# A change to a kernel

A Trainium2 kernel in Tile. Each change is traced through the code before it is run; then its result is given, and at the end why.

## The inputs

From the reference program:

~~~python
D_MODEL = 1024
BATCH = 1
SEQ = 1024
DEPTH = 1
N_HEADS_A = 4
HEAD_DIM_A = 64
W_A = N_HEADS_A * 2 * HEAD_DIM_A
N_HEADS_B = 4
HEAD_DIM_B = D_MODEL // 8
W_B = N_HEADS_B * HEAD_DIM_B
CONV_W = 4
Q_BLOCK = 128
MLSTM_CHUNK = 64
EPS = 1e-6
N_IN = 4 * W_A + 5 * W_B + 2 * N_HEADS_B + 2 * D_MODEL
kernel_name = "hybrid_diffattn_mlstm_gated_merge"
_drawn_inputs = setup_inputs
def setup_inputs(seed: int = 0) -> dict:
    key = jax.random.key(seed)
    ks = jax.random.split(key, 14)
    nrm = jax.random.normal
    x = nrm(ks[0], (BATCH, SEQ, D_MODEL), jnp.float32)
    norm_pre = 1.0 + 0.05 * nrm(ks[1], (DEPTH, D_MODEL), jnp.float32)
    norm_post = 1.0 + 0.05 * nrm(ks[2], (DEPTH, D_MODEL), jnp.float32)
    w_in = nrm(ks[3], (DEPTH, D_MODEL, N_IN), jnp.float32) * D_MODEL ** -0.5
    b_i = 0.1 * nrm(ks[4], (DEPTH, N_HEADS_B), jnp.float32)
    b_f = jnp.linspace(3.0, 6.0, N_HEADS_B, dtype=jnp.float32)[None, :] + 0.01 * nrm(ks[5], (DEPTH, N_HEADS_B), jnp.float32)
    b_if = jnp.concatenate([b_i, b_f], axis=-1)
    conv_qk = nrm(ks[6], (DEPTH, CONV_W, 2 * W_B), jnp.float32) * CONV_W ** -0.5
    lambda_qk = 0.1 * nrm(ks[7], (DEPTH, 4, HEAD_DIM_A), jnp.float32)
    norm_a = 1.0 + 0.05 * nrm(ks[8], (DEPTH, W_A), jnp.float32)
    norm_b = 1.0 + 0.05 * nrm(ks[9], (DEPTH, W_B), jnp.float32)
    w_a = nrm(ks[10], (DEPTH, W_A, D_MODEL), jnp.float32) * W_A ** -0.5
    w_b = nrm(ks[11], (DEPTH, W_B, D_MODEL), jnp.float32) * W_B ** -0.5
    w_out = nrm(ks[12], (DEPTH, D_MODEL, D_MODEL), jnp.float32) * D_MODEL ** -0.5
    return {"x": x, "norm_pre": norm_pre, "norm_post": norm_post, "w_in": w_in,
            "b_if": b_if, "conv_qk": conv_qk, "lambda_qk": lambda_qk,
            "norm_a": norm_a, "norm_b": norm_b, "w_a": w_a, "w_b": w_b, "w_out": w_out}
def setup_inputs(seed=0):
    import zlib
    import numpy as np
    out = dict(_drawn_inputs(seed))
    spreads = {}
    factors = {}
    for name, (base, spread) in spreads.items():
        noise = np.random.default_rng([zlib.crc32(name.encode()), seed]).standard_normal(out[name].shape)
        drawn = base * np.exp(spread * noise) if base else spread * noise
        out[name] = __import__('jax').numpy.asarray(drawn.astype(out[name].dtype))
    for name, factor in factors.items():
        out[name] = (out[name] * factor).astype(out[name].dtype)
    return out
~~~

## The kernel

This version passes the check below. Parts that the changes do not touch are left out, as marked.

~~~python
import math
from contextlib import ExitStack
import concourse.bass as bass
import concourse.tile as tile
from concourse import mybir
from concourse._compat import with_exitstack
# ... lines 7 to 12 stand in the diff
DRAM = bass.MemoryType.DRAM
P = 128
S = 1024
D = 1024
KT = D // P
NT = S // P
EPS = 1e-6
LAM_INIT = 0.8 - 0.6 * math.exp(-0.3 * 0)
NEG = -1.0e30
QA, KA, VA, ZA = 0, 512, 1024, 1536
QB, KB, VB, OB, ZB = 2048, 2560, 3072, 3584, 4096
GATES, GA, GB = 4608, 4616, 5640
NG = 8
CW = 264
@with_exitstack
def kernel_body(
    ctx: ExitStack,
    tc: tile.TileContext,
    x: bass.AP,
    norm_pre: bass.AP,
    norm_post: bass.AP,
    w_in: bass.AP,
    b_if: bass.AP,
    conv_qk: bass.AP,
    lambda_qk: bass.AP,
    norm_a: bass.AP,
    norm_b: bass.AP,
    w_a: bass.AP,
    w_b: bass.AP,
    w_out: bass.AP,
    out: bass.AP,
):
# ... lines 45 to 54 stand in the diff
    ps_m = ctx.enter_context(tc.tile_pool(name="ps_m", bufs=3, space=PSUM))
    w_in_v = w_in[0].rearrange("(k p) n -> p k n", p=P)
    w_a_v = w_a[0].rearrange("(k p) n -> p k n", p=P)
    w_b_v = w_b[0].rearrange("(k p) n -> p k n", p=P)
    w_out_v = w_out[0].rearrange("(k p) n -> p k n", p=P)
    def acc(name):
# ... lines 61 to 73 stand in the diff
    def load_cols(name, view, c0, nk=KT):
        return load_split(
            name, [P, nk, P], [(lambda r: r, view[:, :, c0 : c0 + P])]
# ... lines 77 to 89 stand in the diff
        ks = slice(half * 4, half * 4 + 4)
# ... lines 91 to 115 stand in the diff
    bif = cp.tile([P, NG], F32, name="bif")
    nc.sync.dma_start(bif, b_if[0].partition_broadcast(P))
    nc.sync.dma_start(
        lqk, lambda_qk[0].rearrange("a b -> (a b)").partition_broadcast(P)
    )
    mhalf = cp.tile([P, 8], F32, name="mhalf")
    nc.gpsimd.memset(mhalf, -0.5)
    ones = cp.tile([P, P], F32, name="ones")
    nc.gpsimd.memset(ones, 1.0)
    tri = cp.tile([P, P], F32, name="tri")
    nc.gpsimd.affine_select(
        out=tri, in_=ones, pattern=[[1, P]], compare_op=ALU.is_ge, fill=0.0,
        base=0, channel_multiplier=-1,
    )
    mask = cp.tile([P, P], F32, name="mask")
    nc.gpsimd.memset(mask, 0.0)
    nc.gpsimd.affine_select(
        out=mask, in_=mask, pattern=[[1, P]], compare_op=ALU.is_ge, fill=NEG,
        base=0, channel_multiplier=-1,
# ... lines 135 to 148 stand in the diff
                nc.tensor.transpose(
                    out=pt[:, j * P : (j + 1) * P],
# ... lines 151 to 202 stand in the diff
    nc.vector.tensor_scalar(cols[:, 0:32], pc[:, 0:32], 0.5, None, ALU.mult)
    nc.vector.tensor_scalar(cols[:, 32:36], pc[:, 32:36], 0.5 * (1.0 - LAM_INIT), None, ALU.mult)
    nc.vector.tensor_scalar(cols[:, 36:40], pc[:, 36:40], 0.5, None, ALU.mult)
    lam_s = cp.tile([P, 4], F32, name="lam_s")
    neglam = cp.tile([P, 1], F32, name="neglam")
    for i in range(2):
        nc.vector.tensor_tensor_reduce(
            out=lj, in0=lqk[:, i * 128 : i * 128 + 64], in1=lqk[:, i * 128 + 64 : i * 128 + 128],
            scale=1.0, scalar=0.0, op0=ALU.mult, op1=ALU.add, accum_out=lam_s[:, i : i + 1],
        )
    nc.scalar.activation(lam_s[:, 2:4], lam_s[:, 0:2], AF.Exp)
    nc.vector.tensor_sub(neglam, lam_s[:, 3:4], lam_s[:, 2:3])
    nc.vector.tensor_scalar(neglam, neglam, -LAM_INIT, None, ALU.add)
    ig = gt[:, 0:4, :].rearrange("p h c -> p (h c)")
# ... lines 217 to 223 stand in the diff
    nc.scalar.activation(lf, ga_w, AF.Ln)
    nc.vector.tensor_scalar(ga_c, ga_w, -1.0, None, ALU.add)
    nc.vector.tensor_sub(ga_c, ga_y, ga_c)
    nc.vector.tensor_add(lf, lf, ga_c)
    nc.vector.scalar_tensor_tensor(out=lf, in0=fg, scalar=0.0, in1=lf, op0=ALU.min, op1=ALU.subtract)
    pb = misc("gcum")
    nc.tensor.matmul(pb[:, 0:32], tri, lf, start=True, stop=True)
    nc.tensor.matmul(pb[:, 32:64], ones, lf, start=True, stop=True)
    bb = g32("bb", 64)
    nc.vector.tensor_copy(bb, pb[:, 0:64])
    b_c, bL = bb[:, 0:32], bb[:, 32:64]
    u_c = g32("u_c")
    nc.vector.tensor_sub(u_c, ig, b_c)
    pu = misc("uT")
    nc.tensor.transpose(out=pu[0:32, 0:P], in_=u_c, identity=ident)
    nc.vector.tensor_copy(uT, pu[0:32, 0:P])
    nc.vector.tensor_tensor_scan(
        out=muT[:, 0:P], data0=uT, data1=uT, initial=-3.0e38, op0=ALU.max, op1=ALU.max
    )
    nc.vector.tensor_copy(muT[:, P : 2 * P], muT[:, P - 1 : P].to_broadcast([32, P]))
    pm = misc("mu")
    nc.tensor.transpose(out=pm[:, 0:32], in_=muT[:, 0:P], identity=ident[0:32, 0:32])
    nc.tensor.matmul(pm[:, 32:64], muT[:, P : 2 * P], ident[0:32, 0:32], start=True, stop=True)
    mend, mprev, bLmu = g32("mend"), g32("mprev"), g32("bLmu")
    nc.vector.tensor_add(bLmu, bL, pm[:, 32:64])
    for h in range(4):
        hs = slice(h * 8, h * 8 + 8)
        nc.vector.tensor_tensor_scan(
            out=mend[:, hs], data0=bL[:, hs], data1=bLmu[:, hs], initial=0.0,
            op0=ALU.add, op1=ALU.max,
# ... lines 254 to 258 left out
    gw = g32("gw", 64)
    gexp = g32("gexp", 96)
    g_c, wi_c = gw[:, 0:32], gw[:, 32:64]
    em_c, wk_c, dec_c = gexp[:, 0:32], gexp[:, 32:64], gexp[:, 64:96]
    nc.vector.tensor_tensor(g_c, mprev, pm[:, 0:32], ALU.max)
    nc.vector.tensor_sub(wi_c, mprev, g_c)
    nc.scalar.activation(wi_c, wi_c, AF.Exp)
    nc.vector.scalar_tensor_tensor(out=em_c, in0=b_c, scalar=-1.0, in1=g_c, op0=ALU.mult, op1=ALU.subtract)
    nc.vector.tensor_sub(dec_c, bL, mend)
    nc.vector.tensor_add(wk_c, u_c, dec_c)
    nc.vector.tensor_add(dec_c, dec_c, mprev)
    nc.scalar.activation(gexp, gexp, AF.Exp)
    nc.vector.tensor_scalar(wk_c, wk_c, P ** -0.5, None, ALU.mult)
    pg = misc("gwT")
    nc.tensor.transpose(out=pg[0:64, 0:P], in_=gw, identity=ident)
# ... lines 274 to 337 stand in the diff
        for i, pad in enumerate(pads):
            blk = h + 4 * i
            cv = tp.tile([P, S], F32, tag="CD"[i], name=f"cv{i}_{h}")
            nc.vector.tensor_scalar(cv, pad[:, 0:S], cols[:, blk : blk + 1], None, ALU.mult)
            for t in range(1, 4):
                nc.vector.scalar_tensor_tensor(
                    out=cv, in0=pad[:, t : t + S], scalar=cols[:, t * 8 + blk : t * 8 + blk + 1],
                    in1=cv, op0=ALU.mult, op1=ALU.add,
                )
            th = tp.tile([P, S], F32, tag="E", name=f"th{i}_{h}")
            nc.scalar.activation(th, cv, AF.Tanh)
            nc.vector.scalar_tensor_tensor(
                out=cv, in0=th, scalar=1.0, in1=cv, op0=ALU.add, op1=ALU.mult
            )
            qk.append(cv)
        qc, kc = qk
        dt_ = tp.tile([P, NT, P], F32, tag="F", name=f"dt_{h}")
# ... lines 355 to 358 left out
        qi = tp.tile([P, S], F32, tag="G", name=f"qi_{h}")
# ... lines 360 to 362 left out
        nc.vector.tensor_sub(dt_, mask.unsqueeze(1).to_broadcast([P, NT, P]), dt_)
        nc.gpsimd.tensor_mul(qi, qi, qc)
        raw = tp.tile([P, NT, P + 1], F32, tag="H", name=f"raw_{h}")
        stb = sp.tile([P, 4, NT], F32, tag="stb", name=f"stb_{h}")
        cn = None
        v_h, so_h = vb[h // 2], so[h // 2]
        for c in range(NT):
            hc = h * 8 + c
            cs = slice(c * P, (c + 1) * P)
            nc.scalar.activation(dt_[:, c], dt_[:, c], AF.Exp, bias=u_c[:, hc : hc + 1])
            pst = misc("sT")
            nc.tensor.matmul(pst[:, 0:P], kc[:, cs], qc[:, cs], start=True, stop=True)
            sm = sp.tile([P, P], F32, tag="sm", name="sm")
            nc.vector.scalar_tensor_tensor(
                out=sm, in0=pst[:, 0:P], scalar=P ** -0.5, in1=dt_[:, c], op0=ALU.mult, op1=ALU.mult
            )
            pn = misc("num")
# ... lines 380 to 382 left out
            nc.vector.scalar_tensor_tensor(
                out=raw[:, c], in0=so_h[:, c, h % 2, :], scalar=1.0, in1=pn[:, 0 : P + 1],
                op0=ALU.add, op1=ALU.mult,
            )
            junk = sp.tile([P, P], F32, tag="junk", name="junk")
            nc.scalar.activation(junk, raw[:, c, 0:P], AF.Square, accum_out=stb[:, 1, c : c + 1])
            if c < NT - 1:
                pk = misc("kT")
                nc.tensor.transpose(out=pk[:, 0:P], in_=kc[:, cs], identity=ident)
                kw = sp.tile([P, P], F32, tag="kw", name="kw")
                nc.scalar.activation(kw, pk[:, 0:P], AF.Copy, scale=wk_c[:, hc : hc + 1])
                pu_ = misc("upd")
                nc.tensor.matmul(pu_[:, 0 : P + 1], kw, v_h[:, c, h % 2, :], start=True, stop=True)
                cn_new = sp.tile([P, P + 1], F32, tag="cn", name="cn")
                if c == 0:
                    nc.vector.tensor_copy(cn_new, pu_[:, 0 : P + 1])
                else:
                    nc.vector.scalar_tensor_tensor(
                        out=cn_new, in0=cn, scalar=dec_c[:, hc : hc + 1], in1=pu_[:, 0 : P + 1],
                        op0=ALU.mult, op1=ALU.add,
                    )
                cn = cn_new
        hs = slice(h * 8, h * 8 + 8)
        den = raw[:, :, P]
        ss, dd, rr = (stb[:, i, :] for i in range(1, 4))
        nc.vector.scalar_tensor_tensor(
            out=dd, in0=den, scalar=-1.0, in1=em_c[:, hs], op0=ALU.mult, op1=ALU.max
        )
        nc.vector.tensor_tensor(dd, dd, den, ALU.max)
        nc.vector.scalar_tensor_tensor(
            out=dd, in0=dd, scalar=4.0 * EPS, in1=dd, op0=ALU.mult, op1=ALU.mult
        )
        nc.vector.scalar_tensor_tensor(
            out=ss, in0=ss, scalar=1.0 / P, in1=dd, op0=ALU.mult, op1=ALU.add
        )
        nc.gpsimd.tensor_tensor(rr, ss, mhalf, ALU.pow)
        yt = tp.tile([P, S], F32, tag="N", name=f"yb_{h}")
        return finish_head(raw[:, :, 0:P], rr, cols[:, 36 + h : 37 + h], yt)
    def finish_head(raw, rr, ncol, yt):
        for hf in range(2):
            cs = slice(hf * 4, hf * 4 + 4)
            nc.vector.tensor_mul(
                raw[:, cs], raw[:, cs], rr[:, cs].unsqueeze(2).to_broadcast([P, 4, P])
            )
        return raw, rr, ncol, yt
    def build_gm():
        gm = tp.tile([P, S], F32, tag="L", name="gm")
        nc.gpsimd.iota(gm, pattern=[[-1, S]], base=S - P, channel_multiplier=1,
                       allow_small_or_imprecise_dtypes=True)
        nc.gpsimd.tensor_scalar(gm, gm, -2.0, 0.0, ALU.mult, ALU.add)
        nc.gpsimd.affine_select(
            out=gm, in_=gm, pattern=[[-1, S]], compare_op=ALU.is_ge, fill=-1.0e32,
            base=S - P, channel_multiplier=1,
# ... lines 436 to 461 stand in the diff
            nk = (i + 1) * P
            st = sp.tile([P, 4], F32, tag="ast", name="ast")
            prob = []
            ls = [sth[:, c, i : i + 1] for c in range(2)]
            for c in range(2):
                pss = ps_s.tile([P, S], F32, tag="S", name="S")
                for n0 in range(0, nk, 512):
                    n1 = min(nk, n0 + 512)
# ... lines 470 to 476 stand in the diff
                    scale=-0.125, scalar=3.0e38, op0=ALU.add, op1=ALU.min, accum_out=nm,
                )
                nc.scalar.activation(pr[:, :nk], pr[:, :nk], AF.Exp, bias=nm, scale=-1.0, accum_out=ls[c])
                prob.append(pr)
            nc.vector.reciprocal(st[:, 2:3], ls[1])
            nc.vector.scalar_tensor_tensor(
                out=st[:, 3:4], in0=ls[0], scalar=st[:, 2:3], in1=neglam, op0=ALU.mult, op1=ALU.mult
            )
            nc.vector.scalar_tensor_tensor(
                out=prob[0][:, :nk], in0=prob[1][:, :nk], scalar=st[:, 3:4], in1=prob[0][:, :nk],
                op0=ALU.mult, op1=ALU.add,
            )
            pT = tp.tile([P, NT, P], F32, tag="K", name="pT")
            for j0 in range(0, i + 1, 4):
                j1 = min(i + 1, j0 + 4)
                pt = misc("pT")
                for j in range(j0, j1):
                    nc.tensor.transpose(
                        out=pt[:, (j - j0) * P : (j - j0 + 1) * P],
                        in_=prob[0][:, j * P : (j + 1) * P], identity=ident,
                    )
                nc.scalar.copy(
                    pT[:, j0:j1], pt[:, 0 : (j1 - j0) * P].rearrange("p (j t) -> p j t", t=P)
                )
            pv = misc("pv")
            for j in range(i + 1):
                nc.tensor.matmul(
                    pv[:, 0:P], pT[:, j], va[h // 2][:, j, h % 2, :], start=(j == 0), stop=(j == i)
                )
            nc.scalar.activation(raw[:, i], pv[:, 0:P], AF.Square, accum_out=sth[:, 2, i : i + 1])
            nc.scalar.copy(raw[:, i], pv[:, 0:P])
        l0, ss, dd, rr = sth[:, 0, :], sth[:, 2, :], sth[:, 3, :], sth[:, 4, :]
        nc.vector.scalar_tensor_tensor(out=dd, in0=l0, scalar=EPS, in1=l0, op0=ALU.mult, op1=ALU.mult)
        nc.vector.scalar_tensor_tensor(
            out=ss, in0=ss, scalar=1.0 / P, in1=dd, op0=ALU.mult, op1=ALU.add
# ... lines 512 to 570 stand in the diff
                    f"{name}w{d}", [P, 4, 256],
# ... lines 572 to 579 stand in the diff
                ps = acc("mrg")
                for kt in range(4):
                    y_hi, y_lo = ys[kt]
                    for j, (a, b) in enumerate(((wh, y_hi), (wh, y_lo), (wl, y_hi))):
                        nc.tensor.matmul(
                            ps, a[:, kt, dc], b[:, hs],
                            start=(kt == 0 and j == 0), stop=(kt == 3 and j == 2),
                        )
                nc.vector.scalar_tensor_tensor(
                    out=tg[:, hs], in0=tg[:, hs], scalar=1.0, in1=ps, op0=ALU.add, op1=ALU.mult
# ... lines 590 to 610 stand in the diff
    ssq = cp.tile([P, NT, 4], F32, name="ssq")
    for cc in range(4):
        c0 = cc * 256
        halves = [
            load_split(
                f"o{cc}_{k}", [P, 4, 256],
                [(lambda r: r, w_out_v[:, k * 4 : k * 4 + 4, c0 : c0 + 256])],
            )
            for k in range(2)
        ]
        for tt in range(NT):
            ts_ = slice(tt * P, (tt + 1) * P)
# ... lines 623 to 631 stand in the diff
            nc.scalar.activation(
                junk[:, 0:256], ps[:, 0:256], AF.Square, scale=D ** -0.5,
                accum_out=ssq[:, tt, cc : cc + 1],
            )
            orr = orow[tt // 2][:, tt % 2, :]
            nc.vector.tensor_mul(orr[:, c0 : c0 + 256], ps[:, 0:256], npost[:, c0 : c0 + 256])
            if cc == 0:
                nc.gpsimd.tensor_scalar(
                    ssq[:, tt, 0:1], ssq[:, tt, 0:1], 1.0, 4.0 * EPS, ALU.mult, ALU.add
                )
            else:
                nc.gpsimd.tensor_add(ssq[:, tt, 0:1], ssq[:, tt, 0:1], ssq[:, tt, cc : cc + 1])
# ... lines 644 to 650 stand in the diff
                    nc.vector.scalar_tensor_tensor(
                        out=orr[:, ns], in0=orr[:, ns], scalar=st[:, 2:3], in1=xr[:, ns],
                        op0=ALU.mult, op1=ALU.add,
                    )
                    nc.sync.dma_start(out[0, ts_, ns], orr[:, ns])
_INS = ["x", "norm_pre", "norm_post", "w_in", "b_if", "conv_qk", "lambda_qk",
        "norm_a", "norm_b", "w_a", "w_b", "w_out"]
_OUTS = [((1, S, D), "float32")]
def kernel(**inputs):
    import numpy as _np
    import concourse.bacc as _bacc
    import concourse.tile as _tile
    from concourse import mybir as _mybir
    from concourse.bass_utils import run_bass_kernel_spmd as _run
    nc = _bacc.Bacc("TRN2", target_bir_lowering=False, num_devices=1)
    arrays, args = {}, []
    for name in _INS:
        a = _np.ascontiguousarray(inputs[name])
        arrays[f"in_{name}_dram"] = a
        args.append(nc.dram_tensor(f"in_{name}_dram", a.shape, _mybir.dt.from_np(a.dtype), kind="ExternalInput").ap())
    for i, (shape, dtype) in enumerate(_OUTS):
        dt = _mybir.dt.from_np(_np.dtype(dtype))
        args.append(nc.dram_tensor(f"out_{i}_dram", shape, dt, kind="ExternalOutput").ap())
# ... lines 674 to 677 left out
~~~

## The check

Each version is built for the chip and then run in the instruction-level simulator with its race detector on. The run must end, and the outputs must be finite and agree with the reference within bounds. A version can fail by a data race, a semaphore race, a deadlock, NaN or inf, wrong values, a read of memory that it has not written, or a refusal by the build. The simulator fills memory that was never written with NaN and refuses most reads of bytes that still belong to an earlier tile. Tile gives a tile its slot at its first write; tiles of one tag take their slots in the order in which the code first writes them, while other ready work may be reordered; a deadlock over slots is found when the kernel is built.

## Change 1, to the kernel above

~~~diff
--- before.py
+++ after.py
@@ -7,6 +7,7 @@
 from concourse.masks import make_identity
 F32 = mybir.dt.float32
 F32R = mybir.dt.float32r
+BF16 = mybir.dt.bfloat16
 AF = mybir.ActivationFunctionType
 ALU = mybir.AluOpType
 PSUM = bass.MemoryType.PSUM
@@ -45,10 +46,7 @@
     nc = tc.nc
     cp = ctx.enter_context(tc.tile_pool(name="cp", bufs=1))
     hp = ctx.enter_context(tc.tile_pool(name="hp", bufs=1))
-    wp = ctx.enter_context(tc.tile_pool(name="wp", bufs=3))
-    pp = ctx.enter_context(tc.tile_pool(name="pp", bufs=4))
-    tp = ctx.enter_context(tc.tile_pool(name="tp", bufs=1))
-    sp = ctx.enter_context(tc.tile_pool(name="sp", bufs=2))
+    wp = ctx.enter_context(tc.tile_pool(name="wp", bufs=8))
     dp = ctx.enter_context(tc.tile_pool(name="dp", bufs=1, space=DRAM))
     ps_acc = ctx.enter_context(tc.tile_pool(name="ps_acc", bufs=3, space=PSUM))
     ps_s = ctx.enter_context(tc.tile_pool(name="ps_s", bufs=1, space=PSUM))
@@ -61,13 +59,15 @@
         return ps_acc.tile([P, 512], F32, tag="acc", name=name)
     def misc(name):
         return ps_m.tile([P, 512], F32, tag="m", name=name)
-    def load_split(name, shape, parts, pool=None, tags=("wh", "wl"), bufs=3):
-        pool = wp if pool is None else pool
+    def load_raw(name, shape, parts):
         raw = wp.tile(shape, F32, tag="raw", name=f"raw_{name}", bufs=2)
         for dst, src in parts:
             nc.sync.dma_start(dst(raw), src)
-        hi = pool.tile(shape, F32R, tag=tags[0], name=f"wh_{name}", bufs=bufs)
-        lo = pool.tile(shape, F32R, tag=tags[1], name=f"wl_{name}", bufs=bufs)
+        return raw
+    def load_split(name, shape, parts):
+        raw = load_raw(name, shape, parts)
+        hi = wp.tile(shape, F32R, tag="w", name=f"wh_{name}")
+        lo = wp.tile(shape, F32R, tag="w", name=f"wl_{name}")
         nc.scalar.copy(hi, raw)
         nc.vector.tensor_sub(lo, raw, hi.bitcast(F32))
         return hi, lo
@@ -77,13 +77,26 @@
         )
     ident = cp.tile([P, P], F32, name="ident")
     make_identity(nc, ident)
-    hh = hp.tile([P, KT, S], F32R, tag="hh", name="hh")
-    hl = hp.tile([P, KT, S], F32R, tag="hl", name="hl")
-    x_tags = ("I", "I", "J", "H")
+    hblk = [
+        tuple(hp.tile([P, 4, 512], F32R, tag=f"h{n}{p}", name=f"h{n}{p}") for p in "hl")
+        for n in range(4)
+    ]
+    def hview(kt, part, tsl):
+        half, off = divmod(tsl.start, 512)
+        return hblk[half * 2 + kt // 4][part][:, kt % 4, off : off + tsl.stop - tsl.start]
+    pa_ctx = ExitStack()
+    pa = pa_ctx.enter_context(tc.tile_pool(name="pa", bufs=1))
+    sblk = [
+        tuple(pa.tile([P, 4, 512], F32R, tag=f"s{n}{p}", name=f"s{n}{p}") for p in "hl")
+        for n in range(4)
+    ]
+    def half_tile(name):
+        return pa.tile([P, 4, P], F32, tag="u", name=name, bufs=5)
+    def t_tile(name):
+        return pa.tile([P, 4, P], F32, tag="t", name=name, bufs=4)
     x_tiles = []
     def load_x(tt):
-        xt = tp.tile([P, D], F32, tag=x_tags[tt % 4], name=f"x_{tt}",
-                     bufs=2 if x_tags[tt % 4] == "I" else 1)
+        xt = pa.tile([P, D], F32, tag="x", name=f"x_{tt}", bufs=3)
         nc.sync.dma_start(xt, x[0, tt * P : (tt + 1) * P, :])
         x_tiles.append(xt)
     def half_parts(chunk, half):
@@ -91,25 +104,26 @@
         if chunk == 0:
             return CW, [
                 (lambda r: r[:, :, 0:NG], w_in_v[:, ks, GATES : GATES + NG]),
-                (lambda r: r[:, :, NG:CW], w_in_v[:, ks, VB : VB + 256]),
+                (lambda r: r[:, :, NG:CW], w_in_v[:, ks, VA : VA + 256]),
             ]
-        c0 = {1: VB + 256, 2: OB, 3: OB + 256, 4: VA, 5: VA + 256}[chunk]
+        c0 = {1: VA + 256, 2: VB, 3: VB + 256, 4: OB, 5: OB + 256}[chunk]
         return 256, [(lambda r: r, w_in_v[:, ks, c0 : c0 + 256])]
-    def load_chunk(chunk, **kw):
+    def load_chunk(chunk):
         res = []
         for half in range(2):
             n, parts = half_parts(chunk, half)
-            res.append(load_split(f"c{chunk}_{half}", [P, 4, n], parts, **kw))
+            res.append(load_split(f"c{chunk}_{half}", [P, 4, n], parts))
         return n, res
     load_x(0)
-    npre = tp.tile([P, D], F32, tag="N", name="npre")
+    npre = pa.tile([P, D], F32, tag="npre", name="npre")
     nc.sync.dma_start(npre, norm_pre[0].partition_broadcast(P))
     chunk0 = load_chunk(0)
     load_x(1)
-    chunk1 = load_chunk(1, pool=tp, tags=("A", "B"), bufs=2)
-    scr = tp.tile([P, S], F32, tag="L", name="scr")
+    chunk1 = load_chunk(1)
+    scr = pa.tile([P, 512], F32, tag="u", name="scr", bufs=5)
+    scr2 = pa.tile([P, 512], F32, tag="u", name="scr2", bufs=5)
     lqk, lj, rows = scr[:, 0:256], scr[:, 256:320], scr[0:40, 320:448]
-    uT, muT, gwT = scr[0:32, 448:576], scr[0:32, 576:832], scr[0:64, 832:960]
+    uT, muT, gwT = scr2[0:32, 0:128], scr2[0:32, 128:384], scr2[0:64, 384:512]
     nc.sync.dma_start(rows[0:32, :], conv_qk[0].rearrange("t (b p) -> (t b) p", p=P))
     nc.sync.dma_start(rows[32:36, :], norm_a[0].rearrange("(b p) -> b p", p=P))
     nc.sync.dma_start(rows[36:40, :], norm_b[0].rearrange("(b p) -> b p", p=P))
@@ -135,14 +149,17 @@
     )
     def norm_tile(tt):
         xt = x_tiles[tt]
-        junk = tp.tile([P, D], F32, tag="K", name=f"xj_{tt}")
-        st = sp.tile([P, 3], F32, tag="xst", name=f"xst_{tt}")
+        junk = pa.tile([P, D], BF16, tag="t", name=f"xj_{tt}", bufs=4)
+        st = cp.tile([P, 3], F32, tag="xst", name=f"xst_{tt}", bufs=2)
         nc.scalar.activation(junk, xt, AF.Square, accum_out=st[:, 0:1])
         nc.vector.tensor_scalar(st[:, 1:2], st[:, 0:1], 1.0 / D, EPS, ALU.mult, ALU.add)
         nc.gpsimd.tensor_tensor(st[:, 2:3], st[:, 1:2], mhalf[:, 0:1], ALU.pow)
         nc.vector.scalar_tensor_tensor(
             out=xt, in0=xt, scalar=st[:, 2:3], in1=npre, op0=ALU.mult, op1=ALU.mult
         )
+        row, off = divmod(tt, 4)
+        dst = (slice(None), slice(None), slice(off * P, (off + 1) * P))
+        pts = []
         for half in range(2):
             pt = misc(f"xT_{tt}_{half}")
             for j in range(4):
@@ -151,52 +168,60 @@
                     in_=xt[:, (half * 4 + j) * P : (half * 4 + j + 1) * P],
                     identity=ident,
                 )
-            dst = (slice(None), slice(half * 4, half * 4 + 4), slice(tt * P, (tt + 1) * P))
+            hi, lo = hblk[row * 2 + half]
             src = pt.rearrange("p (k t) -> p k t", k=4)
-            nc.scalar.copy(hh[dst], src)
-            nc.vector.tensor_sub(hl[dst], src, hh[dst].bitcast(F32))
+            nc.scalar.copy(hi[dst], src)
+            nc.vector.tensor_sub(lo[dst], src, hi[dst].bitcast(F32))
+            pts.append(src)
+            if row == 1 and half == 0:
+                a21 = half_tile("a21")
+                nc.scalar.copy(a21, src)
+        if row == 0:
+            return
+        (a11h, a11l), (a12h, a12l) = ([t[dst].bitcast(F32) for t in hblk[n]] for n in (0, 1))
+        s1, s2, s3, s4 = (t_tile(f"s{n}r") for n in (1, 2, 3, 4))
+        nc.vector.tensor_add(s1, a21, pts[1])
+        nc.gpsimd.tensor_sub(s3, a11h, a21)
+        nc.gpsimd.tensor_add(s3, s3, a11l)
+        nc.gpsimd.tensor_sub(s2, s1, a11h)
+        nc.gpsimd.tensor_sub(s2, s2, a11l)
+        nc.gpsimd.tensor_sub(s4, a12h, s2)
+        nc.gpsimd.tensor_add(s4, s4, a12l)
+        for n, raw in ((0, s1), (2, s3), (1, s2), (3, s4)):
+            hi, lo = sblk[n]
+            nc.scalar.copy(hi[dst], raw)
+            nc.vector.tensor_sub(lo[dst], raw, hi[dst].bitcast(F32))
     def tok_mm(chunk, tt):
         n, halves = chunk
         ps = acc("tok")
         ts_ = slice(tt * P, (tt + 1) * P)
         for kt in range(KT):
             wh, wl = halves[kt // 4]
-            for i, (a, b) in enumerate(((hh, wh), (hh, wl), (hl, wh))):
+            for i, (a, b) in enumerate(((0, wh), (0, wl), (1, wh))):
                 nc.tensor.matmul(
-                    ps[:, :n], a[:, kt, ts_], b[:, kt % 4, :],
+                    ps[:, :n], hview(kt, a, ts_), b[:, kt % 4, :],
                     start=(kt == 0 and i == 0), stop=(kt == KT - 1 and i == 2),
                 )
         return ps
     gt = cp.tile([P, NG, NT], F32, name="gt")
-    def big(name, shape, dtype=F32):
-        return pp.tile(shape, dtype, tag="p", name=name)
-    vb = [big(f"vb_{i}", [P, NT, 2, P + 1]) for i in range(2)]
-    so = [big(f"so_{i}", [P, NT, 2, P + 1]) for i in range(2)]
-    for i in range(2):
-        nc.gpsimd.memset(vb[i][:, :, :, P : P + 1], 1.0)
-        nc.gpsimd.memset(so[i][:, :, :, P : P + 1], 0.0)
-    def tok_pass(ch, chunk, tt):
-        ps = tok_mm(chunk, tt)
-        src = ps[:, 0:256].rearrange("p (h e) -> p h e", h=2)
-        if ch == 0:
-            nc.vector.tensor_add(gt[:, :, tt], ps[:, 0:NG], bif)
-            nc.vector.tensor_copy(
-                vb[0][:, tt, :, 0:P], ps[:, NG:CW].rearrange("p (h e) -> p h e", h=2)
-            )
-        elif ch == 1:
-            nc.scalar.copy(vb[1][:, tt, :, 0:P], src)
-        elif ch < 4:
-            nc.scalar.activation(so[ch - 2][:, tt, :, 0:P], src, AF.Tanh, scale=0.5)
-        else:
-            nc.scalar.copy(va[ch - 4][:, tt], src)
+    va_d = dp.tile([NT, P, 512], F32, name="va_d")
+    y_d = dp.tile([8, P, S], F32, name="y_d")
+    z_d = dp.tile([8, P, S], F32, name="z_d")
+    g_d = dp.tile([16, P, S], F32, name="g_d")
+    qk_d = dp.tile([4, 2, 2, P, S], F32, name="qk_d")
     norm_tile(0)
     for tt in range(NT):
         if tt + 2 < NT:
             load_x(tt + 2)
         if tt + 1 < NT:
             norm_tile(tt + 1)
-        tok_pass(0, chunk0, tt)
-        tok_pass(1, chunk1, tt)
+        vst = pa.tile([P, 512], F32, tag="u", name="vst", bufs=5)
+        ps = tok_mm(chunk0, tt)
+        nc.vector.tensor_add(gt[:, :, tt], ps[:, 0:NG], bif)
+        nc.vector.tensor_copy(vst[:, 0:256], ps[:, NG:CW])
+        ps = tok_mm(chunk1, tt)
+        nc.scalar.copy(vst[:, 256:512], ps[:, 0:256])
+        nc.sync.dma_start(va_d[tt], vst)
     cols = cp.tile([P, 40], F32, name="cols")
     pc = misc("rowsT")
     nc.tensor.transpose(out=pc[:, 0:40], in_=rows, identity=ident[0:40, 0:40])
@@ -217,7 +242,8 @@
     fg = gt[:, 4:8, :].rearrange("p h c -> p (h c)")
     def g32(name, n=32):
         return cp.tile([P, n], F32, name=name)
-    ga_abs, ga_y, ga_w, ga_c, lf = (g32(f"gs{i}") for i in range(5))
+    ga_abs, ga_y, ga_w, lf = (g32(f"gs{i}") for i in range(4))
+    ga_c = ga_abs
     nc.vector.scalar_tensor_tensor(out=ga_abs, in0=fg, scalar=-1.0, in1=fg, op0=ALU.mult, op1=ALU.max)
     nc.scalar.activation(ga_y, ga_abs, AF.Exp, scale=-1.0)
     nc.vector.tensor_scalar(ga_w, ga_y, 1.0, None, ALU.add)
@@ -274,64 +300,158 @@
     nc.vector.tensor_copy(gwT, pg[0:64, 0:P])
     gw_d = dp.tile([64, P], F32, name="gw_d")
     nc.sync.dma_start(gw_d, gwT)
-    def proj_half(wt, half, rh=None, rl=None, ks=None):
-        wh, wl = wt
-        rh = hh if rh is None else rh
-        rl = hl if rl is None else rl
-        ks = [(k, k) for k in range(KT)] if ks is None else ks
+    def strassen(name, cols2, emit):
+        raws = [
+            load_raw(
+                f"{name}_{half}", [P, 4, 256],
+                [
+                    (lambda r, j=j: r[:, :, j * P : (j + 1) * P],
+                     w_in_v[:, half * 4 : half * 4 + 4, c : c + P])
+                    for j, c in enumerate(cols2)
+                ] if cols2[1] != cols2[0] + P else
+                [(lambda r: r, w_in_v[:, half * 4 : half * 4 + 4, cols2[0] : cols2[0] + 256])],
+            )
+            for half in range(2)
+        ]
+        b11, b12 = raws[0][:, :, 0:P], raws[0][:, :, P:256]
+        b21, b22 = raws[1][:, :, 0:P], raws[1][:, :, P:256]
+        t1, t2, t3, t4 = (t_tile(f"t{n}") for n in (1, 2, 3, 4))
+        nc.gpsimd.tensor_sub(t1, b12, b11)
+        nc.gpsimd.tensor_sub(t2, b22, t1)
+        nc.gpsimd.tensor_sub(t3, b22, b12)
+        nc.gpsimd.tensor_sub(t4, b21, t2)
+        def product(ps, rhs, raw):
+            wt = wp.tile([P, 2, 4, P], F32R, tag="w", name=f"wt_{name}")
+            nc.scalar.copy(wt[:, 0], raw)
+            nc.vector.tensor_sub(wt[:, 1], raw, wt[:, 0].bitcast(F32))
+            for kt in range(4):
+                for j, (a, b) in enumerate(((0, 0), (0, 1), (1, 0))):
+                    nc.tensor.matmul(
+                        ps, wt[:, a, kt], rhs[b][:, kt],
+                        start=(kt == 0 and j == 0), stop=(kt == 3 and j == 2),
+                    )
+        def utile(nm):
+            return pa.tile([P, 512], F32, tag="u", name=nm, bufs=5)
+        outs = [pa.tile([P, S], F32, tag="x", name=f"o{j}_{name}", bufs=3) for j in range(2)]
+        def oview(i, j):
+            return outs[j][:, i * 512 : i * 512 + 512]
+        a11, a12, _, a22 = hblk
+        s1, s2, s3, s4 = sblk
+        x1, x5, u2, u3 = (utile(n) for n in ("x1", "x5", "u2", "u3"))
+        ps = acc("p1")
+        product(ps, a11, b11)
+        nc.scalar.copy(x1, ps)
+        ps = misc("p6")
+        product(ps, s2, t2)
+        nc.vector.tensor_add(u2, x1, ps)
+        ps = acc("p2")
+        product(ps, a12, b21)
+        nc.vector.tensor_add(oview(0, 0), x1, ps)
+        emit(oview(0, 0))
+        ps = misc("p5")
+        product(ps, s1, t1)
+        nc.scalar.copy(x5, ps)
+        ps = acc("p7")
+        product(ps, s3, t3)
+        nc.vector.tensor_add(u3, u2, ps)
+        nc.gpsimd.tensor_add(u2, u2, x5)
+        nc.gpsimd.tensor_add(oview(1, 1), u3, x5)
+        emit(oview(1, 1))
+        ps = misc("p4")
+        product(ps, a22, t4)
+        nc.vector.tensor_add(oview(1, 0), u3, ps)
+        emit(oview(1, 0))
+        ps = acc("p3")
+        product(ps, s4, b22)
+        nc.vector.tensor_add(oview(0, 1), u2, ps)
+        emit(oview(0, 1))
+        return outs
+    def emit_gate(dst):
+        nc.scalar.activation(dst, dst, AF.Tanh, scale=0.5)
+    def emit_z(dst):
+        th = pa.tile([P, 512], F32, tag="npre", name="zth")
+        nc.scalar.activation(th, dst, AF.Tanh, scale=0.5)
+        nc.vector.scalar_tensor_tensor(
+            out=dst, in0=th, scalar=1.0, in1=dst, op0=ALU.add, op1=ALU.mult
+        )
+    def emit_raw(dst):
+        pass
+    def strassen_qk(h):
+        outs = strassen(f"qk{h}", (QA + h * P, KA + h * P), emit_raw)
+        for j in range(2):
+            hi = pa.tile([P, S], F32R, tag="x", name=f"qkh{j}", bufs=3)
+            nc.scalar.copy(hi, outs[j])
+            nc.sync.dma_start(qk_d[h, j, 0], hi.bitcast(F32))
+            nc.vector.tensor_sub(outs[j], outs[j], hi.bitcast(F32))
+            nc.sync.dma_start(qk_d[h, j, 1], outs[j])
+    def strassen_to(name, c0, emit, dst, slot):
+        outs = strassen(name, (c0, c0 + P), emit)
+        for j in range(2):
+            nc.sync.dma_start(dst[slot + j], outs[j])
+    for i in range(2):
+        strassen_to(f"zb{i}", ZB + i * 256, emit_z, z_d, 4 + 2 * i)
+    for h in range(4):
+        strassen_qk(h)
+    for i in range(4):
+        strassen_to(f"gb{i}", GB + i * 256, emit_gate, g_d, 8 + 2 * i)
+    for i in range(2):
+        strassen_to(f"za{i}", ZA + i * 256, emit_z, z_d, 2 * i)
+    for i in range(4):
+        strassen_to(f"ga{i}", GA + i * 256, emit_gate, g_d, 2 * i)
+    pa_ctx.close()
+    pp = ctx.enter_context(tc.tile_pool(name="pp", bufs=4))
+    tp = ctx.enter_context(tc.tile_pool(name="tp", bufs=1))
+    sp = ctx.enter_context(tc.tile_pool(name="sp", bufs=2))
+    def big(name, shape, dtype=F32):
+        return pp.tile(shape, dtype, tag="p", name=name)
+    vb = [big(f"vb_{i}", [P, NT, 2, P + 1]) for i in range(2)]
+    so = [big(f"so_{i}", [P, NT, 2, P + 1]) for i in range(2)]
+    for i in range(2):
+        nc.gpsimd.memset(vb[i][:, :, :, P : P + 1], 1.0)
+        nc.gpsimd.memset(so[i][:, :, :, P : P + 1], 0.0)
+    def run_tok(ch):
+        chunk = load_chunk(ch)
+        for tt in range(NT):
+            ps = tok_mm(chunk, tt)
+            src = ps[:, 0:256].rearrange("p (h e) -> p h e", h=2)
+            if ch < 4:
+                nc.scalar.copy(vb[ch - 2][:, tt, :, 0:P], src)
+            else:
+                nc.scalar.activation(so[ch - 4][:, tt, :, 0:P], src, AF.Tanh, scale=0.5)
+    def proj_half(wt, half):
         ps = acc("proj")
-        ts_ = slice(half * 512, half * 512 + 512)
-        n = len(ks)
-        for i, (kw, kr) in enumerate(ks):
-            for j, (a, b) in enumerate(((wh, rh), (wh, rl), (wl, rh))):
+        tsl = slice(half * 512, half * 512 + 512)
+        for kt in range(KT):
+            for j, (a, b) in enumerate(((0, 0), (0, 1), (1, 0))):
                 nc.tensor.matmul(
-                    ps, a[:, kw, :], b[:, kr, ts_],
-                    start=(i == 0 and j == 0), stop=(i == n - 1 and j == 2),
+                    ps, wt[a][:, kt, :], hview(kt, b, tsl),
+                    start=(kt == 0 and j == 0), stop=(kt == KT - 1 and j == 2),
                 )
         return ps
-    y_d = dp.tile([8, P, S], F32, name="y_d")
-    def proj_raw(name, col, tag, pad):
+    def proj_pad(name, col, tag):
         wt = load_cols(name, w_in_v, col)
         dst = tp.tile([P, S + 4], F32, tag=tag, name=f"r_{name}", bufs=2)
-        if pad:
-            nc.gpsimd.memset(dst[:, 0:3], 0.0)
-        o = 3 if pad else 0
+        nc.gpsimd.memset(dst[:, 0:3], 0.0)
         for half in range(2):
             ps = proj_half(wt, half)
-            nc.scalar.copy(dst[:, o + half * 512 : o + half * 512 + 512], ps)
+            nc.scalar.copy(dst[:, 3 + half * 512 : 3 + half * 512 + 512], ps)
         return dst
     def qk_proj_b(h):
-        return (proj_raw(f"qb{h}", QB + h * P, "A", True),
-                proj_raw(f"kb{h}", KB + h * P, "B", True))
-    def qk_proj_a(h):
-        return (proj_raw(f"qa{h}", QA + h * P, "A", False),
-                proj_raw(f"ka{h}", KA + h * P, "B", False))
-    def gate_z(col, head, slot):
+        return (proj_pad(f"qb{h}", QB + h * P, "A"), proj_pad(f"kb{h}", KB + h * P, "B"))
+    def gate_z(head, slot):
         raw, rr, ncol, yt = head
-        wt = load_cols(f"z{col}", w_in_v, col)
-        ths = []
-        for half in range(2):
-            ps = proj_half(wt, half)
-            th = sp.tile([P, 512], F32, tag="zt", name="zt")
-            nc.scalar.activation(th, ps, AF.Tanh, scale=0.5)
+        for hf in range(2):
+            hs = slice(hf * 512, hf * 512 + 512)
+            zt = sp.tile([P, 512], F32, tag="zt", name="zt")
+            nc.sync.dma_start(zt, z_d[slot, :, hs])
+            pt = misc("yT")
+            for j in range(4):
+                nc.tensor.transpose(
+                    out=pt[:, j * P : (j + 1) * P], in_=raw[:, hf * 4 + j], identity=ident
+                )
             nc.vector.scalar_tensor_tensor(
-                out=th, in0=th, scalar=1.0, in1=ps, op0=ALU.add, op1=ALU.mult
-            )
-            ths.append(th)
-            if half == 1:
-                continue
-            for hf in range(2):
-                pt = misc("yT")
-                for j in range(4):
-                    nc.tensor.transpose(
-                        out=pt[:, j * P : (j + 1) * P], in_=raw[:, hf * 4 + j], identity=ident
-                    )
-                nc.scalar.activation(
-                    yt[:, hf * 512 : hf * 512 + 512], pt, AF.Copy, scale=ncol
-                )
-        for half in range(2):
-            hs = slice(half * 512, half * 512 + 512)
-            nc.gpsimd.tensor_mul(yt[:, hs], yt[:, hs], ths[half])
+                out=yt[:, hs], in0=pt, scalar=ncol, in1=zt, op0=ALU.mult, op1=ALU.mult
+            )
         nc.sync.dma_start(y_d[slot], yt)
     def mlstm_head(h, pads):
         qk = []
@@ -436,26 +556,28 @@
         )
         return gm
     h0, h1 = slice(0, 64), slice(64, 128)
-    def attn_head(h, qk, gm):
+    def load_stacks(h):
+        if h % 2 == 0:
+            qs = [tp.tile([P, S], F32R, tag="A", name=f"qs{c}_{h}", bufs=2) for c in range(2)]
+            khh = [tp.tile([P, S], F32R, tag="B", name=f"khh{c}_{h}", bufs=2) for c in range(2)]
+            kll = [tp.tile([P, S], F32R, tag="CD"[c], name=f"kll{c}_{h}") for c in range(2)]
+        else:
+            qs = [tp.tile([P, S], F32R, tag="EF"[c], name=f"qs{c}_{h}") for c in range(2)]
+            k2 = hp.tile([P, 2, S], F32R, tag="h0h", name=f"khh_{h}")
+            khh = [k2[:, c] for c in range(2)]
+            k2 = hp.tile([P, 2, S], F32R, tag="h0l", name=f"kll_{h}")
+            kll = [k2[:, c] for c in range(2)]
+        for c in range(2):
+            cr = slice(c * 64, c * 64 + 64)
+            for part, hr in ((0, h0), (1, h1)):
+                nc.sync.dma_start(qs[c][hr, :].bitcast(F32), qk_d[h, 0, part, cr, :])
+                nc.sync.dma_start(khh[c][hr, :].bitcast(F32), qk_d[h, 1, 0, cr, :])
+                nc.sync.dma_start(kll[c][hr, :].bitcast(F32), qk_d[h, 1, 1, cr, :])
+        return qs, khh, kll
+    def attn_head(h, stacks, gm):
         if h > 0:
             nc.gpsimd.tensor_scalar(gm, gm, 0.25, 0.0, ALU.mult, ALU.add)
-        qs = [tp.tile([P, S], F32R, tag="CD"[c], name=f"qs{c}_{h}") for c in range(2)]
-        khh = [tp.tile([P, S], F32R, tag="EF"[c], name=f"khh{c}_{h}") for c in range(2)]
-        kll = [tp.tile([P, S], F32R, tag="GH"[c], name=f"kll{c}_{h}") for c in range(2)]
-        tmp = tp.tile([P, S], F32R, tag="J", name=f"qtmp_{h}")
-        q, k = (t[:, 0:S] for t in qk)
-        nc.scalar.copy(qs[0][h0, :], q[h0, :])
-        nc.scalar.copy(tmp[h1, :], q[h1, :])
-        nc.vector.tensor_sub(tmp[h0, :], q[h0, :], qs[0][h0, :].bitcast(F32))
-        nc.vector.tensor_sub(qs[1][h1, :], q[h1, :], tmp[h1, :].bitcast(F32))
-        nc.sync.dma_start(qs[0][h1, :].bitcast(F32), tmp[h0, :].bitcast(F32))
-        nc.sync.dma_start(qs[1][h0, :].bitcast(F32), tmp[h1, :].bitcast(F32))
-        for c, hr in ((0, h0), (1, h1)):
-            nc.scalar.copy(khh[c][hr, :], k[hr, :])
-            nc.vector.tensor_sub(kll[c][hr, :], k[hr, :], khh[c][hr, :].bitcast(F32))
-        for kk in (khh, kll):
-            nc.sync.dma_start(kk[0][h1, :].bitcast(F32), kk[0][h0, :].bitcast(F32))
-            nc.sync.dma_start(kk[1][h0, :].bitcast(F32), kk[1][h1, :].bitcast(F32))
+        qs, khh, kll = stacks
         raw = tp.tile([P, NT, P], F32, tag="N", name=f"oa_{h}")
         sth = sp.tile([P, 5, NT], F32, tag="sth", name=f"sth_{h}")
         for i in range(NT):
@@ -470,7 +592,7 @@
                     lhs = qs[c][:, i * P : (i + 1) * P]
                     nc.tensor.matmul(pss[:, n0:n1], lhs, khh[c][:, n0:n1], start=True, stop=False)
                     nc.tensor.matmul(pss[:, n0:n1], lhs, kll[c][:, n0:n1], start=False, stop=True)
-                pr = tp.tile([P, S], F32, tag="IJ"[c], name=f"p{c}", bufs=2 - c)
+                pr = tp.tile([P, S], F32, tag="GHJJ"[2 * c + i % 2], name=f"p{c}")
                 nm = st[:, c : c + 1]
                 nc.vector.tensor_tensor_reduce(
                     out=pr[:, :nk], in0=pss[:, :nk], in1=gm[:, (7 - i) * P : S],
@@ -512,59 +634,56 @@
         )
         nc.gpsimd.tensor_tensor(rr, ss, mhalf, ALU.pow)
         return finish_head(raw, rr, cols[:, 32 + h : 33 + h], raw.rearrange("p c t -> p (c t)"))
-    def run_tok(ch):
-        chunk = load_chunk(ch)
-        if ch >= 4:
-            va.append(big(f"va_{ch}", [P, NT, 2, P]))
-        for tt in range(NT):
-            tok_pass(ch, chunk, tt)
-    va = []
     nxt = qk_proj_b(0)
     run_tok(2)
+    run_tok(4)
+    gm = build_gm()
     for h in range(4):
-        yt = mlstm_head(h, nxt)
-        nxt = qk_proj_b(h + 1) if h < 3 else qk_proj_a(0)
-        gate_z(ZB + h * P, yt, 4 + h)
+        head = mlstm_head(h, nxt)
+        if h < 3:
+            nxt = qk_proj_b(h + 1)
+        gate_z(head, 4 + h)
         if h == 0:
             run_tok(3)
-        if h == 2:
-            run_tok(4)
-    gm = build_gm()
+            run_tok(5)
+    va = []
+    for i in range(2):
+        va_i = hp.tile([P, NT, 2, P], F32, tag=f"h1{'hl'[i]}", name=f"va_{i}")
+        nc.sync.dma_start(
+            va_i.rearrange("p t h e -> p t (h e)"),
+            va_d[:, :, i * 256 : i * 256 + 256].rearrange("t p e -> p t e"),
+        )
+        va.append(va_i)
+    stacks = load_stacks(0)
     for h in range(4):
-        yt = attn_head(h, nxt, gm)
-        if h < 3:
-            nxt = qk_proj_a(h + 1)
-        gate_z(ZA + h * P, yt, h)
-        if h == 0:
-            run_tok(5)
+        nxt = load_stacks(h + 1) if h < 3 else None
+        head = attn_head(h, stacks, gm)
+        gate_z(head, h)
+        stacks = nxt
     mr = [big(f"m_{i}", [P, 2, S]) for i in range(4)]
-    def split_y(name, slot, tags):
+    def split_y(name, slot, tiles):
         res = []
         for h in range(4):
-            src = wp.tile([P, S], F32, tag="raw", name=f"{name}_{h}", bufs=2)
-            nc.sync.dma_start(src, y_d[slot + h])
-            y_hi = tp.tile([P, S], F32R, tag=tags[h], name=f"{name}h_{h}", bufs=tbufs[tags[h]])
-            y_lo = tp.tile([P, S], F32R, tag=tags[4 + h], name=f"{name}l_{h}", bufs=tbufs[tags[4 + h]])
+            src = load_raw(f"{name}_{h}", [P, S], [(lambda r: r, y_d[slot + h])])
+            y_hi, y_lo = tiles(h)
             nc.scalar.copy(y_hi, src)
             nc.vector.tensor_sub(y_lo, src, y_hi.bitcast(F32))
             res.append((y_hi, y_lo))
         return res
-    tbufs = {t: (2 if t in "ABI" else 1) for t in "ABCDEFGHIJKLMN"}
-    def merge_pass(name, gcol, w_v, slot, tags, first, ahead):
-        gates = {}
+    yb_t = [hp.tile([P, 2, S], F32R, tag=t, name=f"yb_{t}") for t in ("h2h", "h2l", "h3h", "h3l")]
+    def yb_tiles(h):
+        return yb_t[h][:, 0], yb_t[h][:, 1]
+    def ya_tiles(h):
+        if h < 2:
+            return tuple(
+                tp.tile([P, S], F32R, tag="AB"[h], name=f"ya{h}{p}", bufs=2) for p in "hl"
+            )
+        return tuple(
+            tp.tile([P, S], F32R, tag=("CD", "EF")[h - 2][p], name=f"ya{h}{p}") for p in range(2)
+        )
+    def merge_pass(name, gslot, w_v, slot, tiles, first):
         wts = {}
-        def gate(d):
-            wt = load_cols(f"{name}g{d}", w_in_v, gcol + d * P)
-            if first:
-                tg = mr[d // 2][:, d % 2, :]
-            else:
-                tg = tp.tile([P, S], F32, tag="CD"[d % 2], name=f"{name}t")
-            for half in range(2):
-                ps = proj_half(wt, half)
-                nc.scalar.activation(
-                    tg[:, half * 512 : half * 512 + 512], ps, AF.Tanh, scale=0.5
-                )
-            gates[d] = tg
+        ys = split_y(f"y{name}", slot, tiles)
         def merge(d):
             if d % 2 == 0:
                 wts[d // 2] = load_split(
@@ -572,8 +691,9 @@
                     [(lambda r: r, w_v[:, :, d * P : d * P + 256])],
                 )
             wh, wl = wts[d // 2]
-            tg = gates.pop(d)
             md = mr[d // 2][:, d % 2, :]
+            tg = md if first else tp.tile([P, S], F32, tag="GH"[d % 2], name=f"{name}t")
+            nc.sync.dma_start(tg, g_d[gslot + d])
             dc = slice((d % 2) * P, (d % 2) * P + P)
             for half in range(2):
                 hs = slice(half * 512, half * 512 + 512)
@@ -590,21 +710,19 @@
                 )
                 if not first:
                     nc.vector.tensor_add(md[:, hs], md[:, hs], tg[:, hs])
-        for d in range(ahead):
-            gate(d)
-        ys = split_y(f"y{name}", slot, tags)
         for d in range(8):
-            if d + ahead < 8:
-                gate(d + ahead)
             merge(d)
-    merge_pass("b", GB, w_b_v, 4, "CDEFGHNK", True, 4)
-    merge_pass("a", GA, w_a_v, 0, "AABBIIJL", False, 1)
-    mh = hp.tile([P, KT, S], F32R, tag="hh", name="mh")
-    ml = hp.tile([P, KT, S], F32R, tag="hl", name="ml")
-    for d in range(8):
-        src = mr[d // 2][:, d % 2, :]
-        nc.scalar.copy(mh[:, d], src)
-        nc.vector.tensor_sub(ml[:, d], src, mh[:, d].bitcast(F32))
+    merge_pass("b", 8, w_b_v, 4, yb_tiles, True)
+    merge_pass("a", 0, w_a_v, 0, ya_tiles, False)
+    m_hl = []
+    for i in range(4):
+        m_hi = hp.tile([P, 2, S], F32R, tag=f"h{i}h", name=f"mh_{i}")
+        m_lo = hp.tile([P, 2, S], F32R, tag=f"h{i}l", name=f"ml_{i}")
+        for j in range(2):
+            src = mr[i][:, j, :]
+            nc.scalar.copy(m_hi[:, j], src)
+            nc.vector.tensor_sub(m_lo[:, j], src, m_hi[:, j].bitcast(F32))
+        m_hl.append((m_hi, m_lo))
     npost = tp.tile([P, D], F32, tag="K", name="npost")
     nc.sync.dma_start(npost, norm_post[0].partition_broadcast(P))
     orow = [big(f"o_{i}", [P, 2, D]) for i in range(4)]
@@ -623,9 +741,9 @@
             ps = acc("out")
             for kt in range(KT):
                 wh, wl = halves[kt // 4]
-                for i, (a, b) in enumerate(((mh, wh), (mh, wl), (ml, wh))):
+                for i, (a, b) in enumerate(((0, wh), (0, wl), (1, wh))):
                     nc.tensor.matmul(
-                        ps[:, 0:256], a[:, kt, ts_], b[:, kt % 4, :],
+                        ps[:, 0:256], m_hl[kt // 2][a][:, kt % 2, ts_], b[:, kt % 4, :],
                         start=(kt == 0 and i == 0), stop=(kt == KT - 1 and i == 2),
                     )
             junk = sp.tile([P, 512], F32, tag="zt", name="oj")
@@ -644,7 +762,7 @@
             if cc == 3:
                 st = sp.tile([P, 3], F32, tag="ost", name="ost")
                 nc.gpsimd.tensor_tensor(st[:, 2:3], ssq[:, tt, 0:1], mhalf[:, 0:1], ALU.pow)
-                xr = tp.tile([P, D], F32, tag="EF"[tt % 2], name="xr")
+                xr = tp.tile([P, D], F32, tag="JL"[tt % 2], name="xr")
                 nc.sync.dma_start(xr, x[0, ts_, :])
                 for n0 in range(0, D, 512):
                     ns = slice(n0, n0 + 512)
~~~

### Trace

1. The hunks in order.
   - A BF16 name is added. Pools `pp`, `tp`, `sp` move later; `wp` has 8 buffers on tag `w`, plus `raw` (2).
   - `load_raw` and `load_split` drop pool and tag arguments.
   - `hh`/`hl` become eight `hblk` tiles (h0h..h3l). Pool `pa` holds eight `sblk` tiles and tags `u` (5), `t` (4), `x` (3), `npre`.
   - Chunks are renumbered: 0,1 = VA, 2,3 = VB, 4,5 = OB. `scr` splits into `scr` and `scr2`.
   - `norm_tile` writes the blocks and the sums s1..s4. The token loop stores values to `va_d`. `ga_c` aliases `ga_abs`.
   - `strassen` fills `z_d`, `g_d`, `qk_d`. `pa` closes and `pp`, `tp`, `sp` open.
   - `gate_z`, `load_stacks`, `attn_head` tags, the `va` reload, the merge passes, `m_hl` and `xr` tags change.

2. Does SBUF hold the first phase? The sum is close, so bytes per partition are needed, padded to 32.
   - `cp`: four 512 tiles 2048; bif and mhalf 64; gt 256; cols 160; lam_s and neglam 64; gs0..3 512; bb 256; u_c 128; mend, mprev, bLmu 384; gw 256; gexp 384; xst 64; ssq 128. Total 4704.
   - `hp`: 8 × 8192 = 65536.
   - `wp`: 10 × 4·264·4 = 42240.
   - `pa`: 65536 + u 10240 + t 8192 + x 12288 + npre 4096 = 100352.
   - The sum is 212832. The Trainium skill's SBUF page gives 224 − 16 KiB, about 208 KiB. It just fits, if the left-out lines 254 to 258 allocate nothing.

3. Second phase.
   - `pp`: 4 × 8256 = 33024.
   - `tp`: A and B 4 × 4128 = 16512; C..G 20480; H 4128; J, K, L, N 16384. Total 57504.
   - `sp`: 2 × (512·3 + 544 + 128 + 2048 + 32 + 160 + 32) = 8960.
   - With cp, hp and wp at 112480 the sum is 211968, about 900 bytes below the limit.
   - PSUM stays 3 + 2 + 3 = 8 banks.

4. Are slots of tag `u` enough in the token loop? `scr` holds one from its DMA until `rows` and `lqk` are read after the loop. `scr2` is first written at `uT`, after every `vst`. Four slots rotate over `a21` and `vst`. At tt=3, norm_tile(4) writes `a21` while `vst` of tt 2 may still be going out, with slots spare. At tt=7 only `vst` remains. Each holder depends on earlier work only, so there is no cycle.

5. Tag `t`: the junk tile [P,1024] BF16 is 2048 bytes, equal to [P,4,128] F32. Its `accum_out` is in the F32 tile `st`. Sums are first written s1, s3, s2, s4 and take four slots; the next junk waits for s1, whose readers already have everything. Tag `w`: chunk0 and chunk1 take 4 + 4 = 8 slots, held through the loop; no other `w` tile is written before the loop ends.

6. Block contents. tt=0: row 0, off 0, written to hblk[0] and hblk[1]. tt=5: row 1, off 1, columns 128:256 of hblk[2] and hblk[3]; `a11h` reads the same columns of hblk[0], written by tt=1. tt=7 pairs with tt=3. `hview` with start 640 gives half 1, off 128, block 2 + kt//4, which matches. `nc.vector.tensor_add(s1, a21, pts[1])` has one PSUM input; the gpsimd ops touch SBUF only, as GpSimd has no PSUM port.

7. Is the algebra right? s1=A21+A22, s2=s1−A11, s3=A11−A21, s4=A12−s2. t1=B12−B11, t2=B22−t1, t3=B22−B12, t4=B21−t2. The loop `((0, s1), (2, s3), (1, s2), (3, s4))` places them so that `s1, s2, s3, s4 = sblk` unpacks correctly.
   - C11 = P1+P2.
   - u3 = P1+P6+P7; C22 = u3+P5; C21 = u3+P4, the sign matching the reversed t4.
   - C12 = u2+P5+P3. `u3` reads `u2` before `u2` gains x5, and Tile orders that write after the read.
   Residual halves are kept for every operand, so the result keeps near-fp32 accuracy.

8. Slots in `strassen`. First writes on `u`: x1, u2, x5, u3, four of five. `x`: outs[0], outs[1], then `qkh0` takes the third; `qkh1` waits for qkh0's DMA and subtract, neither of which needs qkh1. `raw` holds both halves; the next call's second half waits for b22's last read. `wt` is [P,2,4,128], 4096 bytes, and products finish in issue order. `zth` in `npre` waits for the last norm, already past. No cycle appears.

9. DRAM slots. zb writes z_d 4..7, za 0..3; gb writes g_d 8..15, ga 0..7. Reads are `z_d[slot]` with 4+h and h, and `g_d[gslot + d]` with 8 and 0. All four heads of `qk_d` are written before `load_stacks(0)`. `va_d` columns i·256 hold heads 2i, 2i+1, in line with `va[h // 2][:, j, h % 2, :]`. Every element read has a writer, and Tile tracks the tiles.

10. Could the F32R stacks go wrong? qs[c] holds q_hi in h0 and q_lo in h1; khh holds k_hi twice, kll k_lo twice, giving all four products over K=128. The low parts are now stored as plain F32 rather than through an F32R write. They are residuals after the high part is removed, so rounding on use costs little. The bitcast DMA form is the one in the removed lines. The Trainium skill does not say how float32r rounds unrounded input.

11. Later slots. mlstm head 0 needs vb[0] and so[0], from run_tok(2) and (4); run_tok(3) and (5) precede head 2. `load_stacks(1)` takes E, F, h0h, h0l; all `hview` readers precede it in code. `load_stacks(2)` precedes attn_head(1) and waits for attn_head(0) only; `load_stacks(3)` waits for attn_head(1). Probabilities: c=0 alternates G and H, c=1 uses J; J frees at the combine, before the next i.

12. In `gate_z` for attention `yt` is a view of `raw`. hf=0 transposes blocks 0..3 into `pt`, then writes columns 0:512, the same blocks; hf=1 uses blocks 4..7. The write follows the transposes through `pt`, so no block is lost. The formula pt·ncol·z equals the old one.

13. Merge: yb tiles use h2h..h3l, free of hview readers; ya uses A, A, B, B, C..F, released by the stacks. `mr` takes four `p` slots after vb and so. `m_hl[kt // 2][a][:, kt % 2, ts_]` matches kt; the h2 and h3 tags wait for pass b. `xr` in J and L follows the last pr and gm. `gm` in L is not disturbed by printed mlstm lines.

14. No step gives a fault. The tightest points are the thin margin of step 2 and the plain-F32 low parts of step 10, closed by the byte sum and by the residual form `outs[j] - hi`. The in-place `gate_z` is the riskiest access and closes on `pt`. The forecast is a pass, with the remaining risk in a build refusal for space.

Verdict before the run: it passes the check (chance of passing: 80 in 100).

### Result

The version passed the check.

## Why change 1 passed

A near version deadlocked:

~~~text
DeadlockException: Deadlock detected!
Tile wh_c1_1_127 (needed by I-129, InstTensorCopy from kernel.py::70) is waiting for a slot of tag 'w' of pool 'wp' (bufs=6); all of that tag's slots are held by wh_c0_0_106, wh_c0_1_113, wh_c1_0_121, wl_c0_0_107, wl_c0_1_114, wl_c1_0_122.
Tile raw_zb1_0_1066 (needed by I-1067, InstDMACopy from kernel.py::64) is waiting for a slot of tag 'raw' of pool 'wp' (bufs=3); all of that tag's slots are held by raw_c1_1_125, raw_zb0_0_919, raw_zb0_1_921.
Tile tok_451 (needed by I-452, InstMatmult from kernel.py::200) is waiting for a slot of tag 'acc' of pool 'ps_acc' (bufs=3); all of that tag's slots are held by tok_226, tok_303, tok_380.
[cut]
~~~

From that version to this one (the hunks that bear on the fault; 3 others are left out):

~~~diff
--- before.py
+++ after.py
@@ -46,5 +47,5 @@
     cp = ctx.enter_context(tc.tile_pool(name="cp", bufs=1))
     hp = ctx.enter_context(tc.tile_pool(name="hp", bufs=1))
-    wp = ctx.enter_context(tc.tile_pool(name="wp", bufs=6))
+    wp = ctx.enter_context(tc.tile_pool(name="wp", bufs=8))
     dp = ctx.enter_context(tc.tile_pool(name="dp", bufs=1, space=DRAM))
     ps_acc = ctx.enter_context(tc.tile_pool(name="ps_acc", bufs=3, space=PSUM))
@@ -60,5 +61,5 @@
         return ps_m.tile([P, 512], F32, tag="m", name=name)
     def load_raw(name, shape, parts):
-        raw = wp.tile(shape, F32, tag="raw", name=f"raw_{name}", bufs=3)
+        raw = wp.tile(shape, F32, tag="raw", name=f"raw_{name}", bufs=2)
         for dst, src in parts:
             nc.sync.dma_start(dst(raw), src)
@@ -96,5 +97,5 @@
     x_tiles = []
     def load_x(tt):
-        xt = pa.tile([P, D], F32, tag="x", name=f"x_{tt}", bufs=4)
+        xt = pa.tile([P, D], F32, tag="x", name=f"x_{tt}", bufs=3)
         nc.sync.dma_start(xt, x[0, tt * P : (tt + 1) * P, :])
         x_tiles.append(xt)
@@ -149,5 +150,5 @@
     def norm_tile(tt):
         xt = x_tiles[tt]
-        junk = pa.tile([P, D], F32, tag="x", name=f"xj_{tt}", bufs=4)
+        junk = pa.tile([P, D], BF16, tag="t", name=f"xj_{tt}", bufs=4)
         st = cp.tile([P, 3], F32, tag="xst", name=f"xst_{tt}", bufs=2)
         nc.scalar.activation(junk, xt, AF.Square, accum_out=st[:, 0:1])
@@ -242,5 +243,6 @@
     def g32(name, n=32):
         return cp.tile([P, n], F32, name=name)
-    ga_abs, ga_y, ga_w, ga_c, lf = (g32(f"gs{i}") for i in range(5))
+    ga_abs, ga_y, ga_w, lf = (g32(f"gs{i}") for i in range(4))
+    ga_c = ga_abs
     nc.vector.scalar_tensor_tensor(out=ga_abs, in0=fg, scalar=-1.0, in1=fg, op0=ALU.mult, op1=ALU.max)
     nc.scalar.activation(ga_y, ga_abs, AF.Exp, scale=-1.0)
~~~

The place most likely to break is tag `w`. `chunk0 = load_chunk(0)` and `chunk1 = load_chunk(1)` each call `load_split` for two halves, and each half takes a hi and a lo tile: 2 × 2 × 2 = 8. The token loop runs `tok_mm(chunk0, tt)` and then `tok_mm(chunk1, tt)` for all eight `tt`, so no chunk 0 tile is released before the last trip. The first chunk 1 product needs both of its halves.

`wp` with `bufs=8` holds exactly that set. With `bufs=6`, the message shows the slots filled by four `c0` tiles and two `c1` tiles, with `wh_c1_1_127` waiting for a seventh. Later token sums then likely pile up: `tok_451` waits while three `tok` tiles hold `acc`. `raw_c1_1_125` cannot be released without its split, and `raw_zb0_0_919` and `raw_zb0_1_921` hold the other two `raw` slots, so `raw_zb1_0_1066` waits too.

The rule comes from the code and the message: every tile of one tag that is live together needs its own slot.

The two added slots cost 2 × 4224 = 8448 bytes. One `raw` slot (4224), one `x` slot (4096) and the `ga_c` alias (128) return the same 8448, leaving the first-phase sum at 212832 against about 208 KiB. Moving `junk` to tag `t` relieves `x`. Eight slots without those cuts: not run.

The trace in hindsight. The forecast was right. Step 5 decided it: "chunk0 and chunk1 take 4 + 4 = 8 slots, held through the loop", exactly the count that six slots failed. Step 14 left this tag out of its tightest points. 

Step 2 rested on left-out lines 254 to 258, and step 13's `gm` remark on left-out `mlstm_head` lines. The build's acceptance settles the space doubt. The passing values settle, for the simulator only, step 10's question about low parts stored as plain F32; rounding on the chip was not run.

To carry over. When weight chunks loaded separately come to share one tag, count every hi and lo tile that must be live across the whole loop and compare that with `bufs`. Then recount the bytes the extra slots cost against the pools open at the same time.
